# A change to a kernel

A Trainium2 kernel in Tile. Each change is traced through the code before it is run; then its result is given, and at the end why.

## The inputs

From the reference program:

~~~python
D_MODEL = 1024
BATCH = 1
SEQ = 1024
DEPTH = 1
EPS = 1e-6
CHUNK = 128
GM_GROUPS = 8
GM_GROUP_DIM = 64
GM_WIDTH = GM_GROUPS * GM_GROUP_DIM
WINDOW = 128
Q_HEADS = 8
KV_HEADS = 2
Q_PER_KV = Q_HEADS // KV_HEADS
HEAD_DIM = 64
ATTN_WIDTH = Q_HEADS * HEAD_DIM
KV_WIDTH = KV_HEADS * HEAD_DIM
REL_BUCKETS = 32
REL_MAX_EXACT = REL_BUCKETS // 2
REL_MAX_DIST = 128
N_GROUPS_MOE = 4
EXPERTS_PER_GROUP = 4
N_EXPERTS = N_GROUPS_MOE * EXPERTS_PER_GROUP
TOP_K = 2
EXPERT_FF = 512
MASK_VALUE = -1e30
SPLIT_SIZES = (GM_WIDTH, GM_WIDTH, ATTN_WIDTH, KV_WIDTH, KV_WIDTH, D_MODEL, D_MODEL)
SPLIT_POINTS = tuple(int(v) for v in np.cumsum(SPLIT_SIZES)[:-1])
IN_WIDTH = int(sum(SPLIT_SIZES))
kernel_name = "hybrid_gmlp_swa_sink_hiermoe_block"
_drawn_inputs = setup_inputs
def setup_inputs(seed: int = 0) -> dict:
    key = jax.random.key(seed)
    ks = jax.random.split(key, 20)
    f32 = jnp.float32
    nrm = lambda k, shape, scale: jax.random.normal(k, shape, f32) * scale
    L = DEPTH
    return {
        "x": jax.random.normal(ks[0], (BATCH, SEQ, D_MODEL), f32),
        "attn_norm_g": 1.0 + nrm(ks[1], (L, D_MODEL), 0.02),
        "w_in": nrm(ks[2], (L, D_MODEL, IN_WIDTH), D_MODEL ** -0.5),
        "gm_v_norm_g": 1.0 + nrm(ks[3], (L, GM_WIDTH), 0.02),
        "gm_w_spatial": nrm(ks[4], (L, GM_GROUPS, CHUNK, CHUNK), CHUNK ** -0.5),
        "gm_b_spatial": 1.0 + nrm(ks[5], (L, GM_GROUPS, CHUNK), 0.02),
        "attn_sinks": nrm(ks[6], (L, Q_HEADS), 0.5),
        "rel_bias": nrm(ks[7], (REL_BUCKETS, Q_HEADS), 0.5),
        "w_proj_a": nrm(ks[8], (L, GM_WIDTH, D_MODEL), GM_WIDTH ** -0.5),
        "w_proj_b": nrm(ks[9], (L, ATTN_WIDTH, D_MODEL), ATTN_WIDTH ** -0.5),
        "w_out": nrm(ks[10], (L, D_MODEL, D_MODEL), D_MODEL ** -0.5),
        "ffn_norm_g": 1.0 + nrm(ks[11], (L, D_MODEL), 0.02),
        "router_group_w": nrm(ks[12], (L, D_MODEL, N_GROUPS_MOE), D_MODEL ** -0.5),
        "router_group_b": nrm(ks[13], (L, N_GROUPS_MOE), 0.01),
        "router_expert_w": nrm(ks[14], (L, N_GROUPS_MOE, D_MODEL, EXPERTS_PER_GROUP), D_MODEL ** -0.5),
        "router_expert_b": nrm(ks[15], (L, N_GROUPS_MOE, EXPERTS_PER_GROUP), 0.01),
        "expert_w_gate": nrm(ks[16], (L, N_EXPERTS, D_MODEL, EXPERT_FF), D_MODEL ** -0.5),
        "expert_w_up": nrm(ks[17], (L, N_EXPERTS, D_MODEL, EXPERT_FF), D_MODEL ** -0.5),
        "expert_w_down": nrm(ks[18], (L, N_EXPERTS, EXPERT_FF, D_MODEL), EXPERT_FF ** -0.5),
        "final_norm_g": 1.0 + nrm(ks[19], (D_MODEL,), 0.02),
    }
def setup_inputs(seed=0):
    import zlib
    import numpy as np
    out = dict(_drawn_inputs(seed))
    spreads = {}
    factors = {'attn_norm_g': 2.819,
     'gm_v_norm_g': 25.859,
     'gm_b_spatial': 14.624,
     'attn_sinks': 49.842,
     'router_group_b': 42.664,
     'router_expert_b': 64.0,
     'final_norm_g': 8.038,
     'ffn_norm_g': 8.0}
    for name, (base, spread) in spreads.items():
        noise = np.random.default_rng([zlib.crc32(name.encode()), seed]).standard_normal(out[name].shape)
        drawn = base * np.exp(spread * noise) if base else spread * noise
        out[name] = __import__('jax').numpy.asarray(drawn.astype(out[name].dtype))
    for name, factor in factors.items():
        out[name] = (out[name] * factor).astype(out[name].dtype)
    return out
~~~

## The kernel

This version passes the check below. Parts that the changes do not touch are left out, as marked.

~~~python
import math
from contextlib import ExitStack
import concourse.bass as bass
import concourse.tile as tile
from concourse import mybir
from concourse._compat import with_exitstack
from concourse.masks import make_identity
F32 = mybir.dt.float32
F32R = mybir.dt.float32r
BF16 = mybir.dt.bfloat16
I32 = mybir.dt.int32
AF = mybir.ActivationFunctionType
# ... lines 13 to 16 left out
P = 128
# ... lines 18 to 22 left out
HT = 4
HS = HT * P
NH = 8
HD = 64
# ... lines 27 to 80 left out
):
# ... lines 82 to 91 left out
    dram = ctx.enter_context(tc.tile_pool(name="dram", bufs=1, space=DRAM))
# ... lines 93 to 95 left out
    const = ctx.enter_context(tc.tile_pool(name="const", bufs=1))
    small = ctx.enter_context(tc.tile_pool(name="small", bufs=2))
    rawp = ctx.enter_context(tc.tile_pool(name="rawp", bufs=3))
    ringp = ctx.enter_context(tc.tile_pool(name="ringp", bufs=5))
    t4 = ctx.enter_context(tc.tile_pool(name="t4", bufs=6))
    slots = ctx.enter_context(tc.tile_pool(name="slots", bufs=12))
    ps = ctx.enter_context(tc.tile_pool(name="ps", bufs=1, space=PSUM))
    def tmp4(shape, dt, name):
        t = t4.tile([P, XW], F32, tag="t4", name=name)
        n = math.prod(shape[1:])
        v = t[0 : shape[0], 0:n]
        if dt != F32:
            v = v.bitcast(dt)
        if len(shape) > 2:
            names = " ".join("abc"[: len(shape) - 1])
            v = v.rearrange(
# ... lines 112 to 119 stand in the diff
        return ps.tile([P, 512], F32, tag="mm", bufs=4, name=name)
    def ps_tp(name):
        return ps.tile([P, 512], F32, tag="tp", bufs=2, name=name)
    def ps_sc(name):
        return ps.tile([P, 512], F32, tag="sc", bufs=2, name=name)
    ident = const.tile([P, P], F32, name="ident")
    make_identity(nc, ident)
    def split_hi_lo(hi, lo, src, scale=None):
        if scale is None:
            nc.scalar.activation(hi, src, AF.Copy)
            nc.vector.tensor_tensor(lo, src, hi, ALU.subtract)
        else:
            nc.scalar.activation(hi, src, AF.Copy, scale=scale)
            nc.vector.scalar_tensor_tensor(lo, src, scale, hi, ALU.mult, ALU.subtract)
    def granule(name, srcs, lo=nc.vector):
        raw = rawp.tile([P, 1024], F32, tag="raw", name=f"raw_{name}")
# ... lines 136 to 138 left out
        nc.scalar.activation(w[:, 0, :], raw, AF.Copy)
        lo.tensor_tensor(w[:, 1, :], raw, w[:, 0, :], ALU.subtract)
        return w
    def mm3(acc, lhi, llo, rhi, rlo, start, stop):
        nc.tensor.matmul(acc, lhi, rhi, start=start, stop=False)
        nc.tensor.matmul(acc, lhi, rlo, start=False, stop=False)
        nc.tensor.matmul(acc, llo, rhi, start=False, stop=stop)
    def rsqrt_steps(dst, src, n, name):
        y = small.tile([P, n], I32, tag=f"rs_y{n}", name=f"{name}_y")
        yield nc.vector.tensor_scalar(y, src.bitcast(I32), -0.5, RSQRT_SEED, ALU.mult, ALU.add)
        z = y[:].bitcast(F32)
        for i, c2 in enumerate(RSQRT_C2):
            t = small.tile([P, n], F32, tag=f"rs_t{n}", name=f"{name}_t{i}")
# ... lines 152 to 157 left out
            if i < 2:
                nxt = small.tile([P, n], F32, tag=f"rs_n{n}", name=f"{name}_n{i}")[:]
            yield nc.vector.scalar_tensor_tensor(nxt, t, -3.0 * c2, z, ALU.add, ALU.mult)
            z = nxt
    def rsqrt(*args):
        for _ in rsqrt_steps(*args):
            pass
    def rms_rstd(src, junk, name):
        ssq = small.tile([P, 1], F32, tag="ssq", name=f"{name}_ssq")
        nc.scalar.activation(junk, src, AF.Square, accum_out=ssq)
        ms = small.tile([P, 1], F32, tag="ms", name=f"{name}_ms")
        nc.vector.tensor_scalar(ms, ssq, 1.0 / D, EPS, ALU.mult, ALU.add)
        rstd = small.tile([P, 1], F32, tag="rstd", name=f"{name}_rstd")
        rsqrt(rstd[:], ms[:], 1, name)
        return rstd
    first_rows_of = [0, CAP]
    def first_row(p):
        if p == len(first_rows_of):
            first_rows_of.append(
# ... lines 177 to 182 left out
    class Granules:
# ... lines 184 to 192 left out
        def load(self, g):
# ... lines 194 to 196 left out
            if g >= 12 and g % 9 in (3, 4):
                raw = moe.tile([P, 1024], F32, tag="raw", name=f"raw_e{g}")[:]
            elif g < 6 or 9 <= g < 12 or g >= 12 and g % 9 in (0, 1, 2):
                raw = rawp.tile([P, 1024], F32, tag="raw", name=f"raw_e{g}")[:]
            else:
                raw = tmp4([P, 1024], F32, f"raw_e{g}")
            for view, src in self.srcs(g):
                nc.sync.dma_start(view(raw), src)
            self.raw.append(raw)
        def take(self, g):
# ... lines 207 to 209 left out
            else:
                w = slot8([P, 2, 1024], F32R, f"w_e{g}")
            self.split_tiles.append(w)
        def fill(self, g, pool_lo=(), later=None):
            w, k = self.split_tiles[g], g % 12
            raw, hi, low = self.raw[g], w[:, 0, :], w[:, 1, :]
            if k < KT:
                f = g2T[:, k : k + 1]
                nc.scalar.activation(hi, raw, AF.Copy, scale=f)
                def lo():
                    nc.vector.scalar_tensor_tensor(low, raw, f, hi, ALU.mult, ALU.subtract)
            else:
                nc.scalar.activation(hi, raw, AF.Copy)
                eng = nc.gpsimd if k in pool_lo else nc.vector
                def lo():
                    eng.tensor_tensor(low, raw, hi, ALU.subtract)
            if later is None:
                lo()
            else:
                later.append(lo)
        def split(self, g, *args, **kw):
# ... lines 231 to 233 left out
            self.fill(g, *args, **kw)
# ... lines 235 to 257 left out
    def setup_consts():
# ... lines 259 to 271 left out
        slot = tmp4([P, P], I32, "slot")
        nc.gpsimd.iota(slot, pattern=[[1, P]], base=0, channel_multiplier=0)
# ... lines 274 to 280 left out
    desc4 = misc[:, 0:4]
    ebase = misc[:, 16:32]
    rank_at = misc[:, 32:48]
    ones_b = const.tile([P, P], BF16, name="ones_b")
    up_b = const.tile([P, P], BF16, name="up_b")
    g2T = const.tile([P, KT], F32, name="g2T")
    ids = const.tile([P, NT], I32, name="ids")
    islot = const.tile([P, P], BF16, name="islot")
    iotas = const.tile([P, 2], F32, name="iotas")
    iota_p, iota_h = iotas[:, 0:1], iotas[:, 1:2]
    ecum = const.tile([P, NE], BF16, name="ecum")
    cnt_i = const.tile([P, NE], I32, name="cnt_i")
    dup_i = const.tile([P, NE], I32, name="dup_i")
    dup2_i = const.tile([P, NE], I32, name="dup2_i")
    start_i = const.tile([P, NE], I32, name="start_i")
    base_i = const.tile([P, NE], I32, name="base_i")
# ... lines 297 to 304 stand in the diff
            nc.scalar.dma_start(rb, rel_bias)
            bk = tmp4([32, 384], F32, "bk")
            nc.scalar.dma_start(bk, c_bucket)
            mrow = tmp4([NH, 384], F32, "mrow")
            nc.scalar.dma_start(mrow, c_maskrow.partition_broadcast(NH))
            pb = ps_sc("ps_bias")
            nc.tensor.matmul(pb[0:NH, 0:384], rb, bk, start=True, stop=True)
            nc.vector.tensor_tensor(mrow, pb[0:NH, 0:384], mrow, ALU.add)
            nc.scalar.dma_start(bias_d, mrow)
            rs = []
            for hh in range(2):
                r = tmp4([P, 4, 2 * P], F32, f"r{hh}")
                nc.scalar.dma_start(
                    r, dram_ap(bias_d[:], hh * 4 * 384, [[1, P], [384, 4], [1, 2 * P]])
                )
                rs.append(r)
            return rs
        def reverse_bias(rs):
            nc.gpsimd.tensor_scalar(nsinks, sinks, -1.0, None, ALU.mult)
            anti = tmp4([P, P], F32, "anti")
# ... lines 325 to 329 left out
            for hh, r in enumerate(rs):
                for j in range(2):
# ... lines 332 to 336 left out
                    nc.scalar.activation(
                        bias[:, 4 * hh + 2 * j : 4 * hh + 2 * j + 2, :].rearrange("p a b -> p (a b)"),
                        pr, AF.Copy,
                    )
        def setup_ws(hf):
            wsT = slot8([P, 2, NG, P], F32R, f"wsT_{hf}")
            for hh in range(2):
                w = tmp4([P, 4, P], F32, f"ws{hh}_{hf}")
# ... lines 345 to 351 left out
                pt = ps_tp(f"ps_ws{hh}_{hf}")
                for g in range(4):
                    nc.tensor.transpose(pt[:, g * P : (g + 1) * P], w[:, g, :], ident)
                sl = slice(4 * hh, 4 * hh + 4)
                split_hi_lo(
                    wsT[:, 0, sl, :].rearrange("p g t -> p (g t)"),
                    wsT[:, 1, sl, :].rearrange("p g t -> p (g t)"), pt,
                )
            return wsT
        def load_gB(src, name):
            g = tmp4([P, D], F32, name)
            nc.scalar.dma_start(g, src.partition_broadcast(P))
            return g
        def proj_T(acc, w, xh):
            for k in range(KT):
                mm3(
                    acc, w[:, 0, k, :], w[:, 1, k, :], xh[0][k // 4][:, k % 4, :], xh[1][k // 4][:, k % 4, :],
# ... lines 369 to 386 left out
        def proj_rows(acc, lhi, llo, gs):
            for k in range(KT):
                g = gs[k // 2]
                mm3(acc, lhi(k), llo(k), g[:, 0, k % 2, :], g[:, 1, k % 2, :], k == 0, k == KT - 1)
        def normed_input(hf, got):
            n0 = hf * HT
            xts = {}
            def load(i):
                xts[i] = tmp4([P, D], F32, f"x_{n0 + i}")
# ... lines 396 to 398 left out
            xh = [
                [slot8([P, 4, HS], F32R, f"xh{i}{q}_{hf}") for q in range(2)] for i in range(2)
            ]
            got["xh"] = xh
            for i in range(HT):
                n = n0 + i
                xn = tmp4([P, D], F32, f"xn_{n}")
                rstd = rms_rstd(xts[i], xn, f"n1_{n}")
                nc.vector.scalar_tensor_tensor(xn, xts[i], rstd, gB1, ALU.mult, ALU.mult)
                if i + 1 < HT:
                    load(i + 1)
                yield
                for q in range(2):
                    pt = ps_tp(f"ps_x_{n}_{q}")
                    for k in range(4):
                        nc.tensor.transpose(
                            pt[:, k * P : (k + 1) * P], xn[:, (4 * q + k) * P : (4 * q + k + 1) * P], ident
                        )
                    sl = (slice(None), slice(None), slice(i * P, (i + 1) * P))
                    split_hi_lo(
                        xh[0][q][sl], xh[1][q][sl], pt[:].rearrange("p (k t) -> p k t", t=P)
                    )
                yield
            gmg = got["gmg"] = tmp4([P, GM], F32, f"gmg_{hf}")
            nc.scalar.dma_start(gmg, gm_v_norm_g[0].partition_broadcast(P))
        def first_input():
            got, gs = {}, []
            with tc.manual_schedule(
                engines={mybir.EngineType.SP, mybir.EngineType.Activation, mybir.EngineType.DVE}
            ):
                steps = normed_input(0, got)
                for lo in ((), (nc.vector,), (nc.gpsimd, nc.vector, nc.gpsimd)):
                    for eng in lo:
                        gs.append(row_granule("gv_0_", w_in, C_V, len(gs), eng))
                    next(steps)
                for _ in steps:
                    pass
            return got["xh"], got["gmg"], gs
        def second_input():
            got = {}
            for _ in normed_input(1, got):
                pass
# ... lines 441 to 446 stand in the diff
            for i in range(HT):
                acc = ps_mm(f"ps_gv_{hf}_{i}")
                proj_rows(
                    acc, lambda k: xh[0][k // 4][:, k % 4, tiles[i]],
                    lambda k: xh[1][k // 4][:, k % 4, tiles[i]], gs,
                )
                gv = tmp2(f"gv_{hf}_{i}")
                act = nc.scalar.activation(gv, acc, AF.Gelu_apprx_tanh)
                if hf == 0 and i == 0:
                    with tc.issue_after(act.ins):
                        load_consts()
                st = small.tile([P, 6], F32, tag="bst", name=f"bst_{hf}_{i}")
                nc.vector.bn_stats(st, gv)
                mv = small.tile([P, 2], F32, tag="mv", name=f"mv_{hf}_{i}")
                nc.vector.bn_aggr(mv, st)
                ve = small.tile([P, 1], F32, tag="ve", name=f"ve_{hf}_{i}")
                nc.vector.tensor_scalar(ve, mv[:, 1:2], EPS, None, ALU.add)
                rs = small.tile([P, 1], F32, tag="lnrs", name=f"lnrs_{hf}_{i}")
                rsqrt(rs[:], ve[:], 1, f"ln_{hf}_{i}")
# ... lines 466 to 479 stand in the diff
            vT = tmp2(f"vT_{hf}")
            nc.scalar.activation(vT, acc, AF.Copy)
# ... lines 482 to 491 stand in the diff
                     w_in[:, C_Q + (4 * g + c) * HD : C_Q + (4 * g + c + 1) * HD].rearrange(
                         "(k p) d -> p k d", p=P))
                    for g in range(2)
                ]
# ... lines 496 to 502 stand in the diff
            wsT = setup_ws(hf)
            sv = slot8([P, HT, GM], F32, f"sv_{hf}")
            for g2 in range(NG // 2):
                pp = ps_mm(f"ps_sv_{hf}_{g2}")
                for j in range(2):
                    g = 2 * g2 + j
                    dsl = slice(g * HD, (g + 1) * HD)
                    mm3(
                        pp[:, j * 256 : (j + 1) * 256], wsT[:, 0, g, :], wsT[:, 1, g, :],
                        vln[0][:, :, dsl], vln[1][:, :, dsl], True, True,
                    )
                for j in range(2):
                    g = 2 * g2 + j
                    nc.scalar.activation(
                        sv[:, :, g * HD : (g + 1) * HD],
                        pp[:, j * 256 : (j + 1) * 256].rearrange("p (c d) -> p c d", d=HD),
# ... lines 519 to 521 left out
            aT = [slot8([P, 4, HS], F32R, f"aT{i}_{hf}") for i in range(2)]
            for i in range(HT):
                acc = ps_mm(f"ps_gu_{hf}_{i}")
                proj_rows(
                    acc, lambda k: xh[0][k // 4][:, k % 4, tiles[i]],
                    lambda k: xh[1][k // 4][:, k % 4, tiles[i]], gs,
                )
                gu = tmp2(f"gu_{hf}_{i}")
                nc.scalar.activation(gu, acc, AF.Gelu_apprx_tanh)
                nc.vector.tensor_tensor(sv[:, i, :], sv[:, i, :], gu, ALU.mult)
                pt = ps_tp(f"ps_a_{hf}_{i}")
                for k in range(4):
                    nc.tensor.transpose(pt[:, k * P : (k + 1) * P], sv[:, i, k * P : (k + 1) * P], ident)
                sl = (slice(None), slice(None), tiles[i])
                split_hi_lo(aT[0][sl], aT[1][sl], pt[:].rearrange("p (k t) -> p k t", t=P))
            mg = [slot8([P, 4, HS], F32, f"mg{i}_{hf}") for i in range(2)]
            bT = [slot8([P, 4, HS], F32R, f"bT{i}_{hf}") for i in range(2)]
            def attn_probs(i, g):
                n = t0 + i
                full = n > 0
# ... lines 542 to 559 stand in the diff
                        nc.vector.tensor_tensor_reduce(
                            out=sc[:, c, 0:kw], in0=pp[:, c2 * 256 : c2 * 256 + kw],
                            in1=bias[:, h, b0 : b0 + kw], scale=-1.0, scalar=nsinks[:, h : h + 1],
                            op0=ALU.add, op1=ALU.min, accum_out=nm[:, c : c + 1],
                        )
                        nc.scalar.activation(
                            sc[:, c, 0:kw], sc[:, c, 0:kw], AF.Exp, bias=nm[:, c : c + 1], scale=-1.0,
                            accum_out=den[:, c : c + 1],
                        )
                es = small.tile([P, 4], F32, tag="es", name=f"es_{n}_{g}")
                nc.vector.tensor_tensor(es, nm, sinks[:, 4 * g : 4 * g + 4], ALU.add)
                nc.scalar.activation(es, es, AF.Exp)
                nc.vector.tensor_tensor(den, den, es, ALU.add)
                rden = small.tile([P, 4], F32, tag="rden", name=f"rden_{n}_{g}")
                nc.vector.reciprocal(rden, den)
                for c in range(4):
                    nc.vector.tensor_scalar(
                        sc[:, c, 0:kw], sc[:, c, 0:kw], rden[:, c : c + 1], None, ALU.mult
                    )
# ... lines 579 to 585 stand in the diff
                    pt = ps_tp(f"ps_pt_{n}_{g}_{kb}")
                    for c in range(4):
                        nc.tensor.transpose(
                            pt[:, c * P : (c + 1) * P], sc[:, c, kb * P : (kb + 1) * P], ident
                        )
# ... lines 591 to 604 stand in the diff
                proj_T(acc, w, xh)
                th = tmp2(f"th{br}{j}_{hf}")
                return th, nc.scalar.activation(th, acc, AF.Tanh, scale=0.5)
            def proj(br, j, wp, srcT):
                acc = ps_mm(f"ps_p{br}{j}_{hf}")
                pc = slice((j % 2) * P, (j % 2 + 1) * P)
                for k in range(4):
                    mm3(
                        acc, wp[:, 0, k, pc], wp[:, 1, k, pc], srcT[0][:, k, :], srcT[1][:, k, :],
                        k == 0, k == 3,
                    )
                return acc
            def wp_granule(br, j):
                cs = slice(j * P, (j + 2) * P)
                if br == "a":
                    srcs = [(lambda r: r[:].rearrange("p (k c) -> p k c", c=2 * P),
                             w_proj_a[:, cs].rearrange("(k p) c -> p k c", p=P))]
                else:
                    srcs = [
                        (lambda r, g=g: r[g * HD : (g + 1) * HD, :].rearrange("p (k c) -> p k c", c=2 * P),
                         w_proj_b[g * 256 : (g + 1) * 256, cs].rearrange("(k p) c -> p k c", p=HD))
# ... lines 626 to 628 left out
            chains = [(i, g) for i in range(HT) for g in range(2)]
            live = []
            for j in range(KT):
                live.append((*chains[j], attn_probs(*chains[j])))
# ... lines 633 to 638 left out
                acc = proj("a", j, wp, aT)
                nc.vector.scalar_tensor_tensor(mg[j // 4][:, j % 4, :], th, 1.0, acc, ALU.add, ALU.mult)
# ... lines 641 to 644 left out
            for j in range(KT):
                if j + 1 < KT:
                    ths.append(gate("b", j + 1, C_GB)[0])
                if j == 0:
                    attn_values(*live.pop(0))
                th = ths[j]
                if j % 2 == 0:
                    wp = wp_granule("b", j)
                if j % 4 == 0:
                    ms.append([slot8([P, 4, HS], F32R, f"ms{j}{i}_{hf}") for i in range(2)])
                acc = proj("b", j, wp, bT)
                dst = mg[j // 4][:, j % 4, :]
                nc.vector.scalar_tensor_tensor(th, th, 1.0, acc, ALU.add, ALU.mult)
                nc.vector.tensor_tensor(dst, dst, th, ALU.add)
                split_hi_lo(ms[-1][0][:, j % 4, :], ms[-1][1][:, j % 4, :], dst, scale=0.5)
            hs = [slot8([P, 2, D], F32, f"h{i}_{hf}") for i in range(2)]
            for i in range(HT):
# ... lines 662 to 668 stand in the diff
                    acc = ps_mm(f"ps_o_{hf}_{nh}_{i}")
                    proj_rows(
                        acc, lambda k: ms[k // 4][0][:, k % 4, tiles[i]],
                        lambda k: ms[k // 4][1][:, k % 4, tiles[i]], gs,
                    )
                    h = hs[i // 2][:, i % 2, nh * 512 : (nh + 1) * 512]
                    nc.vector.tensor_tensor(h, acc, h, ALU.add)
                    last = hf == 1 and nh == 1
                    if last and i < 2:
                        granules.split(2 * i)
                        granules.split(2 * i + 1)
                    if last and i == HT - 1:
                        for g in range(4, 12):
                            granules.load(g)
                        region.enter_context(
                            tc.manual_schedule(
# ... lines 685 to 688 left out
                    routed = {i: i for i in range(HT)} if hf == 1 else {1: 0, 3: 2}
                    if nh == 0 or i not in routed:
                        nc.vector.tensor_copy(lg[:, nh, i, :], pl)
                    else:
                        first = routed[i]
                        steps = route(
                            t0 + first, [hs[t // 2][:, t % 2, :] for t in range(first, i + 1)],
                            ssq[:, :, first : i + 1], lg[:, :, first : i + 1, :], pl,
                        )
                        if last and i == HT - 2:
# ... lines 699 to 701 left out
                        else:
                            both = [waiting, steps] if last and i == HT - 1 else [steps]
# ... lines 704 to 708 left out
        def logits(n, nh, h, ssq):
            junk = tmp2(f"junk_{n}_{nh}")
            nc.scalar.activation(junk, h, AF.Square, accum_out=ssq)
            pt = ps_tp(f"ps_h_{n}_{nh}")
            for k in range(4):
                nc.tensor.transpose(pt[:, k * P : (k + 1) * P], h[:, k * P : (k + 1) * P], ident)
            hT = tmp2(f"hT_{n}_{nh}")
            nc.scalar.activation(hT, pt, AF.Copy)
# ... lines 717 to 723 left out
        def small_tile(shape, tag, n):
            return small.tile([P, *shape], F32, tag=tag, name=f"{tag}_{n}")
# ... lines 726 to 733 left out
        def first_max(mx, oh, vals, name):
            full = list(oh.shape)
            tag = "g" if name[0] == "g" else "e"
            wide = (slice(None),) * (len(full) - 1) + (None,)
            t = small.tile(full, F32, tag=f"ft_{tag}", name=f"ft_{name}")
            r = small.tile(full[:-1], F32, tag=f"fr_{tag}", name=f"fr_{name}")
            d = desc4[(slice(None),) + (None,) * (len(full) - 2) + (slice(None),)].to_broadcast(full)
# ... lines 741 to 745 left out
        def place(i, hl, oh):
            if i == 0:
                xlate.extend(ps_mm(f"ps_late_{nh}") for nh in range(2))
            for nh in range(2):
                cs = slice(nh * 512, (nh + 1) * 512)
# ... lines 751 to 754 left out
        def route(n, hs, ssq, lg, pl):
            T = len(hs)
# ... lines 757 to 761 left out
            rstd = small_tile([T], "rstd2", n)
            yield from rsqrt_steps(rstd[:], ms[:], T, f"n2_{n}")
# ... lines 764 to 767 left out
            for i, h in enumerate(hs):
                row, r = tmp4([P, XW], F32, f"row_{n + i}"), rstd[:, i : i + 1]
                rows.append(row)
                if n + i in LATE:
                    hl = slot8([P, 2, D], F32R, f"hl_{n + i}")
                    nc.scalar.activation(hl[:, 0, :], h, AF.Copy, scale=r)
                nc.scalar.activation(row[:, 0:D], h, AF.Copy, scale=r)
                if n + i in LATE:
                    oh = small.tile([P, P], F32R, tag="place", name=f"place_{n}")
                    late.append((hl, oh))
                    for nh in range(2):
                        cs = slice(nh * 512, (nh + 1) * 512)
                        nc.gpsimd.tensor_tensor(hl[:, 1, cs], row[:, cs], hl[:, 0, cs], ALU.subtract)
# ... lines 781 to 785 left out
            for i in range(T):
                r = rstd[:, i : i + 1]
                if i < T - 1:
                    nc.vector.tensor_tensor(l[:, i, :], lg[:, 0, i, :], lg[:, 1, i, :], ALU.add)
                    a, b = l[:, i, :], rbias
                else:
                    nc.vector.scalar_tensor_tensor(
                        l[:, i, :], lg[:, 0, i, :], r, rbias, ALU.mult, ALU.add
                    )
                    a, b = pl, l[:, i, :]
                for dst, c in ((elv[:, i, :], slice(4, 20)), (gl[:, i, :], slice(0, 4))):
# ... lines 797 to 803 left out
            eb = small.tile([P, T, NE], BF16, tag="eb", name=f"eb_{n}")
# ... lines 805 to 807 left out
            if n == NT - 1:
                counts.append(ps_sc("ps_cnt")[:, 0:NE])
# ... lines 810 to 837 left out
            def weights():
                yield nc.vector.tensor_tensor(
                    ge, gl, gm[:, :, None].to_broadcast([P, T, 4]), ALU.subtract
# ... lines 841 to 844 left out
                yield nc.vector.tensor_tensor(dv, v2, v1, ALU.subtract)
# ... lines 846 to 856 left out
            si = small.tile([P, 2, T], I32, tag="si", name=f"si_{n}")
# ... lines 858 to 887 left out
            if n == LATE[0]:
                xearly.append(slot8([P, 2, D], F32, "xearly")[:, 0, :])
                nc.gpsimd.dma_start(xearly[0], xs_d[0:P, 0:D])
            for i in range(T):
                for j in range(2):
# ... lines 893 to 901 left out
                    puts.append(put)
        def clear_queues(j):
            if j == 0:
                zero = tmp4([P, XW], F32, "zero")
                nc.gpsimd.memset(zero, 0.0)
                nc.gpsimd.memset(zero[:, D + 4 : D + 5].bitcast(I32), NOWHERE)
                zeros.append(zero)
            for e in (2 * j, 2 * j + 1):
                nc.scalar.dma_start(xs_d[e * CAP : e * CAP + P, :], zeros[0])
        zeros = []
        puts = []
        late = []
        counts = []
        xearly = []
        xlate = []
        one = small.tile([P, 1], F32, tag="one", bufs=1, name="one")
        nc.gpsimd.memset(one, 1.0)
        nc.scalar.activation(one, one, AF.Square)
        half(1, *half(0, *first_input()))
        pc = counts[0]
        cnt = small_tile([NE], "sp", "cnt")
        nc.vector.tensor_copy(cnt, pc)
        nc.vector.tensor_copy(cnt_i[:, 0:2], pc[:, 0:2])
        for nh in range(2):
# ... lines 926 to 934 stand in the diff
        def inner(v):
            return v[:, None, :].to_broadcast([P, NE, NE])
        def outer(v):
            return v[:, :, None].to_broadcast([P, NE, NE])
        key = row_tile([NE], "rk", "key")
        nc.vector.scalar_tensor_tensor(key, cnt, float(NE * CAP), ebase, ALU.mult, ALU.subtract)
        for e in range(2):
            nc.vector.memset(key[:, e : e + 1], float((4 - e) * S * NE * CAP))
        big = square_tile("big")
        nc.vector.tensor_tensor(big, inner(key), outer(key), ALU.is_gt)
        rank = row_tile([NE], "el", "rank")
        nc.vector.tensor_reduce(rank, big, AX.X, ALU.add)
        at = square_tile("at")
        nc.vector.tensor_tensor(at, inner(rank), outer(rank_at), ALU.is_equal)
        base = row_tile([NE], "cw", "base")
        nc.vector.tensor_tensor(big, at, inner(ebase), ALU.mult)
# ... lines 951 to 959 left out
        place_tables(slice(2, NE), base)
        yield
    def place_tables(ps, base):
        n = ps.stop - ps.start
        cn = cnt[:, ps]
        st = small.tile([P, n], F32, tag="el2", name=f"st_{n}")
        nc.vector.tensor_scalar(st, cn, float(-P), 0.0, ALU.add, ALU.max)
        nc.vector.tensor_tensor(start_i[:, ps], st, base[:, ps], ALU.add)
        dup = small.tile([P, n], F32, tag="oh1", name=f"dup_{n}")
        nc.vector.tensor_scalar(dup, cn, float(P - 1), None, ALU.add)
        up = small.tile([P, n], I32, tag="oh2", name=f"up_{n}")
        nc.vector.tensor_copy(up, dup)
        nc.vector.tensor_scalar(up, up, 7, 7, ALU.logical_shift_right, ALU.logical_shift_left)
        nc.vector.tensor_tensor(dup, up, cn, ALU.subtract)
        for rows, to in ((iota_p, dup_i), (iota_h, dup2_i)):
            far = small.tile([P, n], F32, tag="oh2", name=f"far_{n}")
            nc.vector.tensor_scalar(far, dup, rows, float(NOWHERE), ALU.is_gt, ALU.mult)
            nc.vector.tensor_copy(to[:, ps], far)
    def load_x(src, name, tag="t4", **kw):
        if tag == "t4":
            xt = tmp4([P, XW], F32, f"xt_{name}")
        elif tag == "s8":
            xt = slot8([P, 2 * D], F32, f"xt_{name}")[:, 0:XW]
        else:
            xt = moe.tile([P, XW], F32, tag=tag, bufs=1, name=f"xt_{name}")
        nc.sync.dma_start(xt, src, **kw)
        return xt
    def transpose_x(xt, name, first=4, meta_src=None, xT=None):
        if xT is None:
            xT = slot8([P, 2, KT, P], F32R, f"xT_{name}")
        meta = moe.tile([P, 8], F32, tag="meta", bufs=4, name=f"meta_{name}")
# ... lines 991 to 995 left out
        for q in range(2):
            pt = ps_tp(f"ps_xT_{name}_{q}")
            for k in range(4):
                nc.tensor.transpose(
                    pt[:, k * P : (k + 1) * P], xt[:, (4 * q + k) * P : (4 * q + k + 1) * P], ident
                )
            pts.append(pt[:].rearrange("p (k t) -> p k t", t=P))
        pieces = [(0, first), (first, 4), (4, 8)] if first < 4 else [(0, 4), (4, 8)]
        for k0, k1 in pieces:
            split_hi_lo(
                xT[:, 0, k0:k1, :], xT[:, 1, k0:k1, :], pts[k0 // 4][:, k0 % 4 : k0 % 4 + k1 - k0, :]
            )
        return xT, meta
    def gate_up_of(xT, e, accs):
# ... lines 1010 to 1013 left out
        def gate_up(f, k):
            fs = slice(f * 256, (f + 1) * 256)
            mm3(
# ... lines 1017 to 1021 left out
        xT, meta, e, dup, name, at=None, keep=False, bank=ps_mm, bank_T=ps_sc, accs=None, done=0
    ):
        at = at or (lambda step: None)
        dn = granules.split_tiles[12 * e + KT : 12 * e + 12]
        hT = moe.tile([P, 2, FK, P], F32R, tag="hT", bufs=1, name=f"hT_{name}")
        accs = accs or [bank(f"ps_gu_{name}_{f}") for f in range(2)]
        gate_up = gate_up_of(xT, e, accs)
        def hidden(f):
            hid = moe.tile([P, 256], F32, tag="hid", name=f"hid_{name}_{f}")
# ... lines 1031 to 1033 left out
        def hidden_T(f, hid):
            pt = bank_T(f"ps_hT_{name}_{f}")
            for k in range(2):
                nc.tensor.transpose(pt[:, k * P : (k + 1) * P], hid[:, k * P : (k + 1) * P], ident)
            ks = slice(2 * f, 2 * f + 2)
            split_hi_lo(
                hT[:, 0, ks, :], hT[:, 1, ks, :], pt[:, 0 : 2 * P].rearrange("p (k t) -> p k t", t=P)
# ... lines 1041 to 1058 left out
        cw, parts = moe.tile([P, 1], F32, tag="cw", name=f"cw_{name}"), small.tile([P, 4], F32, tag="es")
        nc.vector.tensor_tensor_reduce(
            out=parts, in0=meta[:, 0:4], in1=own[:, e, :], scale=1.0, scalar=0.0,
# ... lines 1062 to 1086 left out
        yt = moe.tile([P, XW], F32, tag="yt", bufs=1, name=f"yt_{name}")[:, 0:D]
        nc.scalar.activation(yt[:, 0:512], ys[0], AF.Copy, scale=cw)
        nc.vector.tensor_scalar(yt[:, 512:D], ys[1], cw, None, ALU.mult)
        if dup is not None:
            idx_t = moe.tile([P, 1], I32, tag="idx", name=f"idx_{name}")
# ... lines 1092 to 1099 left out
    def last_rows(e):
# ... lines 1101 to 1105 left out
        meta = moe.tile([P, 8], F32, tag="meta2", bufs=1, name=f"meta2_{e}")
        for part in (slice(0, H), slice(H, P)):
            nc.sync.dma_start(meta[part], xs_d[bass.ds(start + H, H), D:XW], cond=n > P)
        return n, load_x(xs_d[bass.ds(start, P), :], f"{e}l", cond=n > P), meta
    def half_tile(xt, xT, meta, e, name, fill):
# ... lines 1111 to 1113 left out
        hi, lo = slice(0, H), slice(H, P)
        pt = ps_tp(f"ps_xT_{name}")
        for k in range(KT):
            nc.tensor.transpose(pt[:, k * H : (k + 1) * H], xt[lo, k * P : (k + 1) * P], ident[lo, lo])
        xT = xT[:, 0]
        ptk = pt[:].rearrange("p (k t) -> p k t", t=H)
        for ks in (slice(0, 2), slice(2, KT)):
            split_hi_lo(xT[:, ks, hi], xT[:, ks, lo], ptk[:, ks, :])
        fill(0)
        cw = moe.tile([P, 1], F32, tag="cw", name=f"cw_{name}")
        parts = small.tile([P, 4], F32, tag="es", name=f"own_{name}")
        nc.vector.tensor_tensor_reduce(
            out=parts, in0=meta[:, 0:4], in1=own[:, e, :], scale=1.0, scalar=0.0,
            op0=ALU.mult, op1=ALU.add, accum_out=cw,
        )
        idx = moe.tile([P, 1], I32, tag="idx", name=f"idx_{name}")
        nc.gpsimd.tensor_tensor(idx, meta[:, 4:5].bitcast(I32), dup2_i[:, e : e + 1], ALU.add)
        hT = moe.tile([P, 2, FK, P], F32R, tag="hT", bufs=1, name=f"hT_{name}")[:, 0]
# ... lines 1132 to 1138 left out
        def hidden(f):
            low = tmp2(f"low_{name}_{f}")[hi]
            nc.scalar.activation(low, accs[f][lo], AF.Copy)
            hid = moe.tile([P, 256], F32, tag="hid", name=f"hid_{name}_{f}")[hi]
# ... lines 1143 to 1147 left out
        def hidden_T(f, hid):
            pt = ps_tp(f"ps_hT_{name}_{f}")[:, 0:P]
            for k in range(2):
                nc.tensor.transpose(
                    pt[:, k * H : (k + 1) * H], hid[:, k * P : (k + 1) * P], ident[hi, hi]
                )
            ks = slice(2 * f, 2 * f + 2)
            split_hi_lo(hT[:, ks, hi], hT[:, ks, lo], pt.rearrange("p (k t) -> p k t", t=H))
# ... lines 1156 to 1176 left out
        yt = moe.tile([P, XW], F32, tag="yt", bufs=1, name=f"yt_{name}")[hi, 0:D]
        for nh in range(2):
            cs = slice(nh * 512, (nh + 1) * 512)
            low = tmp2(f"ylow_{name}_{nh}")[hi]
            nc.scalar.activation(low, ys[nh][lo], AF.Copy, scale=cw[lo])
# ... lines 1182 to 1186 left out
    def more_tiles(e, n, xlast, mlast, fill, first):
        banks = {"bank": ps_sc, "bank_T": ps_tp}
        xT = slot8([P, 2, KT, P], F32R, f"xT_{e}l")
# ... lines 1190 to 1234 left out
    place_tables(slice(0, 2), ebase)
# ... lines 1236 to 1273 left out
    fj = slot8([P, 2, D], F32, "fj")
    fgB, junk = fj[:, 0, :], fj[:, 1, :]
    nc.sync.dma_start(fgB, final_norm_g.partition_broadcast(P))
    def token_rows(meta, dup, name, tag="raw"):
        idx = meta[:, 4:5].bitcast(I32)
        if dup is not None:
            idx_t = moe.tile([P, 1], I32, tag="idx", name=f"idx_{name}")
            nc.gpsimd.tensor_tensor(idx_t, idx, dup, ALU.add)
            idx = idx_t[:]
        if tag == "s8":
            hr = slot8([P, 2, D], F32, f"hr_{name}")[:, 0, :]
        else:
            hr = moe.tile([P, D], F32, tag=tag, name=f"hr_{name}")[:]
        nc.gpsimd.memset(hr, 0.0)
        nc.gpsimd.indirect_dma_start(
            out=hr, out_offset=None, in_=h_d[:],
            in_offset=bass.IndirectOffsetOnAxis(ap=idx, axis=0),
            bounds_check=S - 1, oob_is_err=False,
        )
# ... lines 1293 to 1299 stand in the diff
        nc.vector.scalar_tensor_tensor(row, row, rstd, g, ALU.mult, ALU.mult)
    def add_rows(ys, cw, rows, name):
        ssq = small.tile([P, 2], F32, tag="nm", name=f"ssqf_{name}")
        for nh in range(2):
            cs = slice(nh * 512, (nh + 1) * 512)
            nc.vector.scalar_tensor_tensor(rows[:, cs], ys[nh], cw, rows[:, cs], ALU.mult, ALU.add)
            nc.scalar.activation(junk[:, cs], rows[:, cs], AF.Square, accum_out=ssq[:, nh : nh + 1])
        return ssq
    puts = []
    def put(rows, idx):
        p = nc.gpsimd.indirect_dma_start(
            out=out, out_offset=bass.IndirectOffsetOnAxis(ap=idx, axis=0),
            in_=rows, in_offset=None, bounds_check=S - 1, oob_is_err=False,
        )
        for before in puts:
            tc.declare_no_dep(p.ins, before.ins, reason="an expert has a token once")
        puts.append(p)
    def finish(rows, ssq, idx, name, also=()):
        lo, hi = slice(0, 512), slice(512, D)
        nc.gpsimd.tensor_tensor(rows[:, hi], rows[:, hi], fgB[:, hi], ALU.mult)
        for other in also:
            put(*other)
        nc.vector.tensor_tensor(ssq[:, 0:1], ssq[:, 0:1], ssq[:, 1:2], ALU.add)
        rstd = final_rstd(ssq[:, 0:1], 1, name)
        final_scale(rows[:, lo], rstd, fgB[:, lo])
        nc.scalar.activation(rows[:, hi], rows[:, hi], AF.Copy, scale=rstd)
# ... lines 1326 to 1328 left out
    for m in range(NT):
        if m < 3:
            h = rawp.tile([P, 1024], F32, tag="raw", name=f"hb_{m}")[:]
        else:
            h = tmp4([P, D], F32, f"hb_{m}")
        nc.sync.dma_start(h, h_d[m * P : (m + 1) * P, :])
        hb.append(h)
    ssqs = [small.tile([P, 5 - g], F32, tag="ssq4", name=f"ssqf_{g}") for g in range(2)]
    def squares(m):
        nc.scalar.activation(junk, hb[m], AF.Square, accum_out=ssqs[m // 4][:, m % 4 : m % 4 + 1])
    def all_rows(ys, cw, rows, name):
        rstd = []
        def scale(m):
            r = rstd[m // 4][:, m % 4 : m % 4 + 1]
            if m in (1, 3, 7):
                nc.scalar.activation(hb[m], hb[m], AF.Copy, scale=r)
# ... lines 1345 to 1352 left out
        rstd.append(final_rstd(ssqs[0], 5, f"{name}0"))
        yield
        for m in range(4):
            scale(m)
# ... lines 1357 to 1363 left out
        rstd.append(final_rstd(ssqs[1], 4, f"{name}1"))
        yield
        scale(4)
        scale(5)
        yield
        scale(6)
        scale(7)
        final_scale(rows, rstd[0][:, 4:5], fgB)
# ... lines 1372 to 1379 left out
    other = ps_sc, ps_tp
    ys, cw = expert_tile(xT, meta, e, None, f"{e}", early_squares, keep=True)
    with tc.If(n > P):
# ... lines 1383 to 1389 left out
        ys_l, cw_l = expert_tile(xl, ml, e, None, f"{e}l", beside, True, *other)
# ... lines 1391 to 1393 left out
        with tc.If(n > 2 * P):
            with tc.For_i(1, (n - 1) // P, 1) as j:
# ... lines 1396 to 1401 left out
                ys_m, cw_m = expert_tile(xm, mm, e, None, f"{e}m", None, True, *other)
                finish(rows_m, add_rows(ys_m, cw_m, rows_m, f"{e}m"), idx_m, f"{e}m")
    with tc.If(n <= P):
        for _ in all_rows(ys, cw, rows, f"{e}b"):
# ... lines 1406 to 1430 left out
def kernel(**inputs):
# ... lines 1432 to 1439 left out
    for name in _INS + _CONSTS:
        a = _np.ascontiguousarray(inputs[name] if name in inputs else consts[name])
        arrays[f"in_{name}_dram"] = a
        args.append(nc.dram_tensor(f"in_{name}_dram", a.shape, _mybir.dt.from_np(a.dtype), kind="ExternalInput").ap())
    for i, (shape, dtype) in enumerate(_OUTS):
        dt = _mybir.dt.from_np(_np.dtype(dtype))
        args.append(nc.dram_tensor(f"out_{i}_dram", shape, dt, kind="ExternalOutput").ap())
# ... lines 1447 to 1451 left out
~~~

## The check

Each version is built for the chip and then run in the instruction-level simulator with its race detector on. The run must end, and the outputs must be finite and agree with the reference within bounds. A version can fail by a data race, a semaphore race, a deadlock, NaN or inf, wrong values, a read of memory that it has not written, or a refusal by the build. The simulator fills memory that was never written with NaN and refuses most reads of bytes that still belong to an earlier tile. Tile gives a tile its slot at its first write; tiles of one tag take their slots in the order in which the code first writes them, while other ready work may be reordered; a deadlock over slots is found when the kernel is built.

## Change 1, to the kernel above

~~~diff
--- before.py
+++ after.py
@@ -112,8 +112,9 @@
                 f"p ({names}) -> p {names}", **dict(zip("abc", shape[1:]))
             )
         return v
+    t2_pool = []
     def tmp2(name):
-        return t4.tile([P, 512], F32, tag="t2", bufs=3, name=name)
+        return t2_pool[-1].tile([P, 512], F32, tag="t2", bufs=len(t2_pool) + 1, name=name)
     def slot8(shape, dt, name):
         return slots.tile(shape, dt, tag="s8", name=name)
     def ps_mm(name):
@@ -297,8 +298,10 @@
     own = const.tile([P, NE, 4], F32, name="own")
     with ExitStack() as dctx:
         dense = dctx.enter_context(tc.tile_pool(name="dense", bufs=1))
-        kT = dense.tile([P, 2, 5 * P], F32R, name="kT")
-        vt = dense.tile([P, 2, 5, P], F32R, name="vt")
+        t2_pool.append(dense)
+        k2 = [dense.tile([P, 5 * P], F32R, name=f"k2{g}") for g in range(2)]
+        klo = dense.tile([P, 5 * P], F32R, name="klo")
+        vt = dense.tile([P, 5, 2, P], F32R, name="vt")
         bias = dense.tile([P, NH, 2 * P], F32, name="bias")
         def setup_bias():
             rb = small.tile([32, NH], F32, tag="rb", bufs=1, name="rb")
@@ -441,6 +444,7 @@
             return got["xh"], got["gmg"], None
         def half(hf, xh, gmg, gs):
             t0 = hf * HT
+            halves = [slice(0, HD), slice(HD, P)]
             tiles = [slice(i * P, (i + 1) * P) for i in range(HT)]
             gs = gs or row_granules(f"gv_{hf}_", w_in, C_V)
             vln = [slot8([P, HT, GM], F32R, f"vln{i}_{hf}") for i in range(2)]
@@ -466,14 +470,21 @@
                 nc.vector.scalar_tensor_tensor(gv, gv, mv[:, 0:1], gmg, ALU.subtract, ALU.mult)
                 split_hi_lo(vln[0][:, i, :], vln[1][:, i, :], gv, scale=rs[:, 0:1])
             rs = setup_bias() if hf == 0 else None
-            qT = [slot8([P, 4, HS], F32R, f"qT{i}_{hf}") for i in range(2)]
+            qS = [slot8([P, 4, HS], F32R, f"qS{g}_{hf}") for g in range(2)]
             if hf > 0:
-                nc.scalar.activation(kT[:, :, 0:P], kT[:, :, 4 * P : 5 * P], AF.Copy)
-                nc.scalar.activation(vt[:, :, 0, :], vt[:, :, 4, :], AF.Copy)
+                for t in (*k2, klo):
+                    nc.scalar.activation(t[:, 0:P], t[:, 4 * P : 5 * P], AF.Copy)
+                nc.scalar.activation(vt[:, 0], vt[:, 4], AF.Copy)
             w = col_granule(f"k_{hf}", C_K)
             acc = ps_mm(f"ps_k_{hf}")
             proj_T(acc, w, xh)
-            split_hi_lo(kT[:, 0, P : 5 * P], kT[:, 1, P : 5 * P], acc)
+            for g in range(2):
+                gp = halves[g]
+                nc.scalar.activation(k2[g][gp, P : 5 * P], acc[gp], AF.Copy)
+                nc.vector.tensor_tensor(
+                    klo[gp, P : 5 * P], acc[gp], k2[g][gp, P : 5 * P], ALU.subtract
+                )
+                nc.scalar.activation(k2[g][halves[1 - g], P : 5 * P], acc[gp], AF.Copy)
             w = col_granule(f"v_{hf}", C_VV)
             acc = ps_mm(f"ps_v_{hf}")
             proj_T(acc, w, xh)
@@ -482,10 +493,11 @@
             pt = ps_tp(f"ps_vt_{hf}")
             for i in range(HT):
                 nc.tensor.transpose(pt[:, i * P : (i + 1) * P], vT[:, i * P : (i + 1) * P], ident)
-            split_hi_lo(
-                vt[:, 0, 1:5, :].rearrange("p t d -> p (t d)"),
-                vt[:, 1, 1:5, :].rearrange("p t d -> p (t d)"), pt,
-            )
+            for g in range(2):
+                split_hi_lo(
+                    vt[:, 1:5, g, halves[g]], vt[:, 1:5, g, halves[1 - g]],
+                    pt[:].rearrange("p (t d) -> p t d", d=P)[:, :, halves[g]],
+                )
             for c in range(4):
                 raw_cols = [
                     (lambda r, g=g: r[:].rearrange("p (k g d) -> p k g d", g=2, d=HD)[:, :, g, :],
@@ -496,7 +508,11 @@
                 w = granule(f"q{c}_{hf}", raw_cols)[:].rearrange("p s (k c) -> p s k c", c=P)
                 acc = ps_mm(f"ps_q{c}_{hf}")
                 proj_T(acc, w, xh)
-                split_hi_lo(qT[0][:, c, :], qT[1][:, c, :], acc, scale=HD ** -0.5)
+                for g in range(2):
+                    split_hi_lo(
+                        qS[g][halves[g], c, :], qS[g][halves[1 - g], c, :], acc[halves[g]],
+                        scale=HD ** -0.5,
+                    )
             if hf == 0:
                 reverse_bias(rs)
                 setup_consts()
@@ -542,18 +558,16 @@
                 kw = 2 * P if full else P
                 k0 = i * P if full else P
                 b0 = 0 if full else P
-                gp = slice(g * HD, (g + 1) * HD)
+                gp = halves[g]
                 sc = tmp4([P, 4, 2 * P], F32, f"sc_{n}_{g}")
                 nm = small.tile([P, 4], F32, tag="nm", name=f"nm_{n}_{g}")
                 den = small.tile([P, 4], F32, tag="den", name=f"den_{n}_{g}")
                 for j in range(2):
                     pp = ps_sc(f"ps_s_{n}_{g}_{j}")
                     for c2 in range(2):
-                        mm3(
-                            pp[:, c2 * 256 : c2 * 256 + kw],
-                            qT[0][gp, 2 * j + c2, tiles[i]], qT[1][gp, 2 * j + c2, tiles[i]],
-                            kT[gp, 0, k0 : k0 + kw], kT[gp, 1, k0 : k0 + kw], True, True,
-                        )
+                        q, o = qS[g][:, 2 * j + c2, tiles[i]], pp[:, c2 * 256 : c2 * 256 + kw]
+                        nc.tensor.matmul(o, q, k2[g][:, k0 : k0 + kw], start=True, stop=False)
+                        nc.tensor.matmul(o, q[gp], klo[gp, k0 : k0 + kw], start=False, stop=True)
                     for c2 in range(2):
                         c = 2 * j + c2
                         h = 4 * g + c
@@ -579,7 +593,7 @@
                 return sc
             def attn_values(i, g, sc):
                 n = t0 + i
-                gp = slice(g * HD, (g + 1) * HD)
+                gp, other = halves[g], halves[1 - g]
                 nk = 2 if n > 0 else 1
                 pv = ps_mm(f"ps_pv_{n}_{g}")
                 for kb in range(nk):
@@ -591,14 +605,16 @@
                     pT = tmp4([P, 2, 512], F32R, f"pT_{n}_{g}_{kb}")
                     split_hi_lo(pT[:, 0, :], pT[:, 1, :], pt)
                     vb = i + kb + (2 - nk)
-                    mm3(
-                        pv, vt[:, 0, vb, :], vt[:, 1, vb, :], pT[:, 0, :], pT[:, 1, :],
-                        kb == 0, kb == nk - 1,
-                    )
-                split_hi_lo(
-                    bT[0][gp, :, tiles[i]], bT[1][gp, :, tiles[i]],
-                    pv[gp, :].rearrange("p (c t) -> p c t", t=P),
-                )
+                    for part in range(2):
+                        nc.tensor.matmul(
+                            pv, vt[:, vb, g, :], pT[:, part, :],
+                            start=kb + part == 0, stop=kb == nk - 1 and part == 1,
+                        )
+                b = tmp4([P, 4, P], F32, f"b_{n}_{g}")[gp]
+                pv = pv[:].rearrange("p (c t) -> p c t", t=P)
+                nc.scalar.activation(b, pv[other], AF.Copy)
+                nc.vector.tensor_tensor(b, pv[gp], b, ALU.add)
+                split_hi_lo(bT[0][gp, :, tiles[i]], bT[1][gp, :, tiles[i]], b)
             def gate(br, j, c_gate):
                 w = col_granule(f"g{br}{j}_{hf}", c_gate + j * P)
                 acc = ps_mm(f"ps_g{br}{j}_{hf}")
@@ -662,7 +678,7 @@
                 nc.sync.dma_start(hs[i // 2][:, i % 2, :], x[(t0 + i) * P : (t0 + i + 1) * P, :])
             xh_next = None
             ssq = small.tile([P, 2, HT], F32, tag="ssq4", name=f"ssq4_{hf}")
-            lg = small.tile([P, 2, HT, 20], F32, tag="lg", name=f"lg_{hf}")
+            lg = small.tile([P, 2, HT, 20], F32, tag="lg", bufs=1, name=f"lg_{hf}")
             for nh in range(2):
                 gs = row_granules(f"wo{nh}_{hf}_", w_out, nh * 512)
                 for i in range(HT):
@@ -926,9 +942,10 @@
             cs = slice(nh * 512, (nh + 1) * 512)
             nc.vector.tensor_tensor(xearly[0][:, cs], xlate[nh], xearly[0][:, cs], ALU.add)
     moe = ctx.enter_context(tc.tile_pool(name="moe", bufs=2))
+    t2_pool.append(moe)
     def order_experts():
         def square_tile(name):
-            t = t4.tile([P, 512], F32, tag="t2", bufs=3, name=name)
+            t = tmp2(name)
             return t[:, 0 : NE * NE].rearrange("p (a b) -> p a b", b=NE)
         def row_tile(shape, tag, n):
             return small.tile([P, *shape], F32, tag=tag, name=f"{tag}_{n}")
@@ -1293,7 +1310,7 @@
         return hr, idx
     def final_rstd(ssq, n, name):
         nc.vector.tensor_scalar(ssq, ssq, 1.0 / D, EPS, ALU.mult, ALU.add)
-        rstd = small.tile([P, n], F32, tag="lg", name=f"rstdf_{name}")
+        rstd = small.tile([P, n], F32, tag="rstdf", name=f"rstdf_{name}")
         rsqrt(rstd[:], ssq[:], n, f"n3_{name}")
         return rstd
     def final_scale(row, rstd, g):
~~~

### Trace

1. The hunks, in order.
- `tmp2` takes tag "t2" from `t2_pool[-1]`, with `len(t2_pool) + 1` buffers.
- `dense` joins that list. `kT` becomes `k2[0]`, `k2[1]` and `klo`, and `vt` is reshaped to [P, 5, 2, P].
- `halves` is added.
- The K, V and Q splits write to partition or column halves, and the hf=1 carry copies change.
- Scores take two matmuls instead of three, into the same "sc" banks.
- Values take two matmuls per block, then a fold through a new "t4" tile `b`.
- `lg` gets bufs=1.
- `moe` joins `t2_pool`, and `square_tile` uses `tmp2`.
- `final_rstd` uses the new tag "rstdf".

2. Does `t2_pool[-1]` always name an open pool? `dense` is appended right after it opens, before any printed `tmp2` call. `gv`, `vT`, `gu`, `th`, `junk` and `hT` are all created inside `half`, while `dense` is open. The printed lines between the last `half` and `t2_pool.append(moe)` (`cnt`, `cnt_i`, the `xearly` sum) call no `tmp2`. The list then has length 2, so `moe` gives three buffers, as before. `big` and `at` are the two live in `order_experts`. Closed for the printed lines.

3. Are two "t2" buffers enough in the dense phase? `gv_i`, `vT` and `gu_i` each die in their own iteration, so one is live.
- In the printed b loop, trip j=0 holds `ths[0]` and writes `ths[1]`, then consumes `ths[0]`. Trip 3 writes `ths[4]` after trip 2 consumed `ths[2]`, so `ths[3]` and `ths[4]` are live. Trip 7 writes none. The peak is two.
- In `logits`, `junk` dies at its own Square, and `hT` is held until TensorE has read it.
- The manual region near the end of half 1 keeps code order, and a serial order with at most two live has no cycle. The middle of the a loop is left out; its printed use of `th` needs one tile, plus a possible lookahead.

4. Space, in bytes per partition.
- Before, `dense` had 5120 + 5120 + 8192 = 18432, and "t2" in `t4` had 3 × 2048 = 6144: together 24576.
- Now `k2` has 2 × 2560 = 5120, `klo` 2560, `vt` 5120, `bias` 8192 and "t2" 4096: together 25088, that is 512 more.
- `lg` is 2 × 4 × 20 × 4 = 640 bytes, and losing one buffer gives back 640. "rstdf" takes two tiles of at most 20 bytes, 64 together if rounded to 32. The net is about −64 in this phase.
- In the later phase "t2" only moves, so the total falls. No growth.

5. Does `lg` with one buffer block? `lg_0` is read by the routes of half 0 at i = 1 and i = 3, with nh = 1. `lg_1` is first written in half 1, after those reads in code order, and no `lg_0` read depends on half 1. For "rstdf", `all_rows` holds two results in `rstd`, and the default is two buffers. Both hold on the printed lines.

6. K. For g=0, ACT writes `k2[0][0:64, 128:640]` from `acc[0:64]`, DVE writes `klo[0:64]` from two inputs that start at the same partition, and ACT writes `k2[0][64:128]` from `acc[0:64]`. For g=1 the halves swap. Every row of all three tiles is thus written in columns 128–639. Can ACT move 64 partitions? The kernel already does so in `nc.scalar.activation(low, accs[f][lo], AF.Copy)`, where `low` is a `[hi]` slice. Same-bank reads by ACT and DVE are serialized by dependency tracking.

7. Are columns 0–127 read unwritten? At n=0, `k0` is P and `kw` is P. At n=1, `k0` = 128. In half 1 the loop over `(*k2, klo)` first copies columns 512–639 to 0–127, before the new split overwrites them, and the overlap in tiles orders the two. `vt[:, 0]` is copied from `vt[:, 4]` the same way. At n=0, `vb` = 0 + 0 + 1 = 1. Clean.

8. Q. `qS[g]` holds the high part on `halves[g]` and the low part on `halves[1 - g]`. The DVE `scalar_tensor_tensor` reads PSUM and SBUF at one start partition and writes 64 away. Is the shifted DVE output legal? The Trainium skill's Vector model treats input and output start quadrants separately, and restricts two SBUF inputs, of which there is only one here. Starts are 0 or 64 with 64 rows.

9. Scores. The first matmul contracts 128 rows: q_hi·k_hi + q_lo·k_hi. The second contracts `gp`: q_hi·k_lo. That is the old three-term sum. For c2=0 start sets the bits, and the second matmul adds. c2=1 clears the bank's bits only after the first group has ended, and uses other columns.

10. Could the 128-row and 64-row matmuls collide in one bank? The Trainium skill's PSUM page warns of different row tiles of one tiling mode in one bank × quadrant. A 128-row matmul occupies every row group, so no 64-row tile is disjoint from it, and matmuls complete in program order. Within one `pp` all 64-row matmuls use the same `gp`. The next user of a bank waits for its readers. The page does not describe a collision for this pair, and no two disjoint row tiles meet.

11. Values. `vt[:, vb, g, :]` puts v_hi in columns `halves[g]` and v_lo in `halves[1 - g]`, from `pt` columns `halves[g]`, of shape [P, 4, 64] on both sides. `pv[gp]` then holds v_hi·(p_hi + p_lo) and `pv[other]` v_lo·(p_hi + p_lo). For nk=2 the flags run start, middle, middle, stop; for nk=1 start, stop. All terms are present, with lo·lo as a small extra.

12. The fold: ACT copies `pv[other]` to `b` on `gp`, DVE adds `pv[gp]` in place, and `split_hi_lo` writes `bT` on `gp`. Only the written rows of `b` are read. Its DVE inputs share a start partition. Does `b` overfill "t4"? It is first written after the `pT` reads that finish `pv`, when `sc` and `pT` can be released, so the serial peak does not rise.

13. Weighed: nothing printed fails. The riskiest new access is the 128-row then 64-row accumulation into one "sc" bank, closed by `start=True, stop=False` followed by `start=False, stop=True` in TensorE order on overlapping rows. What remains open is the left-out a loop with two "t2" buffers. The forecast is a pass.

Verdict before the run: it passes the check (chance of passing: 82 in 100).

### Result

The version passed the check.

## Why change 1 passed

A near version deadlocked:

~~~text
DeadlockException: Deadlock detected!
Tile rstdf_15a1_20288 (needed by I-20304, InstTensorScalarPtr from kernel.py::161) is waiting for a slot of tag 'lg' of pool 'small' (bufs=1); all of that tag's slots are held by rstdf_15a0_20207.
If the tiles on a line above must be live at the same time, raise bufs= for their tag or give some of them another tag.
  line 1464, in kernel: with _tile.TileContext(nc) as tc:
~~~

From that version to this one:

~~~diff
--- before.py
+++ after.py
@@ -1311,5 +1311,5 @@
     def final_rstd(ssq, n, name):
         nc.vector.tensor_scalar(ssq, ssq, 1.0 / D, EPS, ALU.mult, ALU.add)
-        rstd = small.tile([P, n], F32, tag="lg", bufs=1, name=f"rstdf_{name}")
+        rstd = small.tile([P, n], F32, tag="rstdf", name=f"rstdf_{name}")
         rsqrt(rstd[:], ssq[:], n, f"n3_{name}")
         return rstd
~~~

The tightest place is `final_rstd`. `all_rows` is a generator that appends `final_rstd(ssqs[0], 5, f"{name}0")` to `rstd`, and later `final_rstd(ssqs[1], 4, f"{name}1")`. After the second append it still calls `scale(6)` and `scale(7)`, which read `rstd[1]`, and then `final_scale(rows, rstd[0][:, 4:5], fgB)`, which reads `rstd[0]`. In the code order, which the manual region keeps on VectorE here, the first result is therefore read after the second is written, so both must be live together.

In the passing version `rstd = small.tile([P, n], F32, tag="rstdf", ...)` names no `bufs`, so it takes the pool default from `tc.tile_pool(name="small", bufs=2)`: two slots for two live tiles.

The near version had `tag="lg", bufs=1`. Its message says `rstdf_15a1_20288` waits for a slot of tag `'lg'` held by `rstdf_15a0_20207`. These are the second and first results. The holder is released only after its last reader, `final_scale`, which comes later in the code than the write that waits.

The deciding rule comes from the message and the code: tiles live together need as many slots under their tag. The change gives `lg` one slot for the logits alone and moves the final results to their own tag. Before the change, `lg` had the default two slots, which protected the same pair.

The trace in hindsight. The forecast was right. Step 5 decided it: `all_rows` holds two results and the default is two buffers; the near version's deadlock shows that this count matters. The pass also settles the a loop left open in steps 3 and 13, with two "t2" slots, and for the simulator the shifted writes of steps 6 and 8. Step 10's pairing of 128-row and 64-row matmuls is settled in the simulator only; on a chip it is not run. Steps 2, 3 and 5 rested in part on left-out lines.

To carry over. When a change cuts a tag to one buffer or moves a tile to another tag, list every tile under that tag and find the last reader of each: a result kept in a list, as in `rstd.append(...)`, and, on an engine whose code order a manual region keeps, read after the next one is written needs its own slot.
